# A change to a kernel

A Trainium2 kernel in Tile for eight cores. Each change is traced through the code before it is run; then its result is given, and at the end why.

## The inputs

From the reference program:

~~~python
D_MODEL = 1024
BATCH = 1
SEQ = 128
DEPTH = 1
DEC_BATCH = 1
DEC_SEQ = 1024
PAST_LEN = 128
GRID_W = 64
MIX_WIDTH = D_MODEL
POOL_WIDTH = MIX_WIDTH // 2
LRU_WIDTH = MIX_WIDTH - POOL_WIDTH
IN_WIDTH = POOL_WIDTH + 2 * LRU_WIDTH
POOL_WINDOWS = (2, 4, 8, 16)
POOL_GROUPS = len(POOL_WINDOWS)
POOL_GROUP_DIM = POOL_WIDTH // POOL_GROUPS
LRU_HEADS = 8
LRU_HEAD_DIM = LRU_WIDTH // LRU_HEADS
CONV_WIDTH = 4
CONV_LEFT = 2
LRU_C = 8.0
N_DIRS = 2
D_FF = ((8 * D_MODEL + 3 * 256 - 1) // (3 * 256)) * 256
N_MOD = 6
NORM_EPS = 1e-6
kernel_name = 'hymba_pool_rglru_prefix_dit_step'
_drawn_inputs = setup_float32
def setup_float32(seed: int = 0) -> dict:
    key = jax.random.key(0)
    ks = jax.random.split(key, 24)
    f32 = jnp.float32
    nrm = lambda k, shape, s: jax.random.normal(k, shape, f32) * s
    a0 = jax.random.uniform(ks[20], (DEPTH, N_DIRS, LRU_WIDTH), f32, minval=0.9, maxval=0.999)
    s0 = a0 ** (1.0 / LRU_C)
    lam = jnp.log(s0) - jnp.log1p(-s0)
    return {
        'x_prompt': nrm(ks[0], (BATCH, SEQ, D_MODEL), 1.0),
        'x_sample': nrm(ks[1], (DEC_BATCH, DEC_SEQ, D_MODEL), 1.0),
        'c': nrm(ks[2], (DEC_BATCH, D_MODEL), 1.0),
        'state_lru': nrm(ks[3], (DEC_BATCH, DEPTH, N_DIRS, LRU_WIDTH), 0.5),
        'c_ctx': nrm(ks[4], (D_MODEL,), 1.0),
        'w_mod': nrm(ks[5], (DEPTH, D_MODEL, N_MOD * D_MODEL), D_MODEL ** -0.5),
        'b_mod': nrm(ks[6], (DEPTH, N_MOD * D_MODEL), 0.01),
        'norm_mix_pre': 1.0 + nrm(ks[7], (DEPTH, D_MODEL), 0.05),
        'norm_mix_post': 1.0 + nrm(ks[8], (DEPTH, D_MODEL), 0.05),
        'norm_ffn_pre': 1.0 + nrm(ks[9], (DEPTH, D_MODEL), 0.05),
        'norm_ffn_post': 1.0 + nrm(ks[10], (DEPTH, D_MODEL), 0.05),
        'w_in': nrm(ks[11], (DEPTH, D_MODEL, IN_WIDTH), D_MODEL ** -0.5),
        'w_pool': nrm(ks[12], (DEPTH, POOL_GROUPS, POOL_GROUP_DIM, POOL_GROUP_DIM), POOL_GROUP_DIM ** -0.5),
        'pool_scale': 1.0 + nrm(ks[13], (DEPTH, POOL_WIDTH), 0.1),
        'conv_w': nrm(ks[14], (DEPTH, CONV_WIDTH, LRU_WIDTH), CONV_WIDTH ** -0.5),
        'conv_b': nrm(ks[15], (DEPTH, LRU_WIDTH), 0.01),
        'lru_w_a': nrm(ks[16], (DEPTH, N_DIRS, LRU_HEADS, LRU_HEAD_DIM, LRU_HEAD_DIM), LRU_HEAD_DIM ** -0.5),
        'lru_b_a': nrm(ks[17], (DEPTH, N_DIRS, LRU_WIDTH), 0.01),
        'lru_w_x': nrm(ks[18], (DEPTH, N_DIRS, LRU_HEADS, LRU_HEAD_DIM, LRU_HEAD_DIM), LRU_HEAD_DIM ** -0.5),
        'lru_b_x': nrm(ks[19], (DEPTH, N_DIRS, LRU_WIDTH), 0.01),
        'lru_lambda': lam,
        'w_out': nrm(ks[21], (DEPTH, MIX_WIDTH, D_MODEL), MIX_WIDTH ** -0.5),
        'w_ffn_in': nrm(ks[22], (DEPTH, D_MODEL, 2 * D_FF), D_MODEL ** -0.5),
        'w_ffn_out': nrm(ks[23], (DEPTH, D_FF, D_MODEL), D_FF ** -0.5),
    }
def setup_float32(seed=0):
    import zlib
    import numpy as np
    out = dict(_drawn_inputs(seed))
    spreads = {}
    factors = {'state_lru': 3.714,
     'b_mod': 3.214,
     'pool_scale': 2.99,
     'conv_b': 3.501,
     'lru_b_a': 45.719,
     'lru_b_x': 8.0}
    for name, (base, spread) in spreads.items():
        noise = np.random.default_rng([zlib.crc32(name.encode()), seed]).standard_normal(out[name].shape)
        drawn = base * np.exp(spread * noise) if base else spread * noise
        out[name] = __import__('jax').numpy.asarray(drawn.astype(out[name].dtype))
    for name, factor in factors.items():
        out[name] = (out[name] * factor).astype(out[name].dtype)
    return out
def setup_inputs():
    return {k: jnp.asarray(v).astype(jnp.bfloat16) for k, v in setup_float32(0).items()}
~~~

## The kernel

This version passes the check below. Parts that the changes do not touch are left out, as marked.

~~~python
from contextlib import ExitStack
import ml_dtypes
import numpy as np
from concourse import mybir
import concourse.bass as bass
from concourse.libnrt import (
    PhysicalAddress,
    get_dma_mask_from_physical,
    logical_to_physical_core_id,
)
from concourse.masks import make_identity
F = mybir.dt.float32
B = mybir.dt.bfloat16
AF = mybir.ActivationFunctionType
AL = mybir.AluOpType
G = [list(range(8))]
CORES = ("core_a", "core_b", "hbm")
WIN = (2, 4, 8, 16)
def input_shard_spec():
    return {
        "x_sample": (None, CORES, None),
        "state_lru": (None, None, None, CORES),
        "conv_w": (None, None, CORES),
        "conv_b": (None, CORES),
        "lru_w_a": (None, None, CORES, None, None),
        "lru_w_x": (None, None, CORES, None, None),
        "lru_b_a": (None, None, CORES),
        "lru_b_x": (None, None, CORES),
        "lru_lambda": (None, None, CORES),
        "w_ffn_out": (None, "hbm", None),
    }
def _target(arm, rank):
    lg = arm.logical - arm.logical % 8 + rank
    phys = logical_to_physical_core_id(lg, arm.node_id_4)
    pa = PhysicalAddress.from_phys(phys, node_id=arm.node_id_4)
    mask = get_dma_mask_from_physical(int(arm) % 128, phys)
    return dict(pid=pa.pnc, routing_id=pa.rid, dma_engine_mask=mask)
def _engines_from(arm, rank):
    lg = arm.logical - arm.logical % 8 + rank
    phys = logical_to_physical_core_id(lg, arm.node_id_4)
    return bin(get_dma_mask_from_physical(phys, int(arm) % 128)).count("1")
def _band(length):
    t = np.arange(length)
    m = np.zeros((length, len(WIN), length), np.float32)
    for g, w in enumerate(WIN):
        lo = np.maximum(t - w // 2, 0)
        hi = np.minimum(t + w - 1 - w // 2 + 1, length)
        for o in range(length):
            m[lo[o] : hi[o], g, o] = 1.0 / (hi[o] - lo[o])
            m[o, g, o] -= 1.0
    return m
def kernel(tc, ins, outs):
    nc = tc.nc
    ET = mybir.EngineType
    POOL = ET.Pool
# ... lines 56 to 66 left out
    bp_d = nc.inline_tensor(bp.astype(ml_dtypes.bfloat16), name="bp_tab")
    pid = nc.sync.partition_id()
    wstart = nc.sync.snap(pid * 37 // 20 * 8)
    with tc.manual_schedule(
        engines={ET.PE, ET.Activation, ET.DVE, ET.SP}
    ), tc.sbuf_pool(name="s", bufs=1) as P, tc.sbuf_pool(name="rot", bufs=3) as R, tc.psum_pool(
        name="ps", bufs=8
    ) as PS, tc.sbuf_pool(name="w", bufs=1) as W, ExitStack() as early:
        E = early.enter_context(tc.sbuf_pool(name="early", bufs=1))
        def psum(name, dt=F):
            return PS.tile([128, 512 if dt == F else 1024], dt, name=name, tag="ps")
        def after(dma, event):
            tc.add_manual_dep(
                dma.ins,
                event.ins.name,
                mybir.DependencyInfo(mybir.DependencyClass.Sync, mybir.DependencyReason.DATA),
                reason="pacing of bulk loads",
            )
        rowsA = E.tile([128, 128], B, name="rowsA")
        rowsB = E.tile([128, 128], B, name="rowsB")
        wm1 = E.tile([128, 8, 256], B, name="wm1")
        wm2 = E.tile([128, 8, 512], B, name="wm2")
        xs = P.tile([128, 1024], B, name="xs")
        xp = P.tile([48, 1024], B, name="xp")
        wx = W.tile([128, 8, 512], B, name="wx", offset=0)
        wg = W.tile([128, 8, 512], B, name="wg", offset=8192)
        wp = W.tile([128, 8, 512], B, name="wp", offset=16384)
        wo = P.tile([128, 8, 1024], B, name="wo")
        w1 = P.tile([128, 8, 2, 1408], B, name="w1")
        ident = P.tile([128, 128], B, name="ident")
        make_identity(nc, ident[:])
        ones = P.tile([128, 128], B, name="ones")
        nc.vector.memset(ones[:], 1.0)
        eps = P.tile([128, 1], F, name="eps")
        nc.vector.memset(eps[:], 1e-6)
        zero = P.tile([128, 128], B, name="zero")
        nc.vector.memset(zero[:], 0.0)
        dummy = P.tile([128, 1], F, name="dummy")
        ss = P.tile([128, 3], F, name="ss")
        nc.vector.memset(ss[:], 1.0)
        def preload(func):
            nc.scalar.activation(dummy[:], eps[:], func)
        scratch = psum("scratch")
        def warm(n):
            for _ in range(n):
                nc.tensor.matmul(
                    scratch[:, 0:256], zero[:], zero[:].unsqueeze(1).to_broadcast([128, 2, 128]),
                    start=True, stop=True,
                )
        LNEXP = "natural_log_exp_and_others"
        def vec(ap):
            return ap.rearrange("(k p) -> k p", p=128)
        nc.scalar.dma_start(out=rowsA[0:8, :], in_=vec(ins["c"][0]))
        nc.scalar.dma_start(out=rowsA[8:16, :], in_=vec(ins["c_ctx"]))
        preload(AF.Tanh)
        wmod = ins["w_mod"][0]
        def load_rows(dst, src, k0, k1):
            return nc.sync.dma_start(
                out=dst[:, k0:k1, :],
                in_=src[128 * k0 : 128 * k1].rearrange("(k p) c -> p k c", p=128),
            )
        wm1s = wmod[:, bass.ds(pid * 256, 256)]
        load_rows(wm1, wm1s, 0, 4)
        load_rows(wm1, wm1s, 4, 8)
        nc.sync.dma_start(out=xs[:], in_=ins["x_sample"][0])
        nc.sync.dma_start(out=xp[0:16], in_=ins["x_prompt"][0, bass.ds(pid * 16, 16), :])
# ... lines 133 to 136 left out
        wstage = E.tile([128, 2, 64], B, name="wstage")
# ... lines 138 to 151 left out
        wpool = P.tile([128, 4, 128], B, name="wpool")
        bandS = E.tile([128, 4, 128], B, name="bandS")
        bandP = E.tile([32, 4, 16], B, name="bandP")
# ... lines 155 to 162 left out
        wa = P.tile([128, 128], B, name="wa")
        wxg = P.tile([128, 128], B, name="wxg")
        xin = E.tile([64, 1160], B, name="xin")
# ... lines 166 to 168 left out
        vA = P.tile([128, 26], F, name="vA")
# ... lines 170 to 172 left out
        th = P.tile([128, 16], F, name="th")
        nc.scalar.activation(th[:], vA[:, 0:16], AF.Tanh, scale=0.5)
        nc.scalar.preload_act_table_set(LNEXP)
        sc = P.tile([128, 8, 2], B, name="sc")
# ... lines 177 to 184 left out
        def modulate(wm, n, bias, name):
            pmod = psum("pmod" + name)
            for i in range(n):
                for k in range(8):
                    nc.tensor.matmul(
                        pmod[:, 2 * i : 2 * i + 2],
                        wm[:, k, 128 * i : 128 * i + 128],
                        sc[:, k, :],
                        start=(k == 0),
                        stop=(k == 7),
                    )
            mine = P.tile([128, n, 2], F, name="mine" + name)
            nc.vector.scalar_tensor_tensor(
                mine[:],
                pmod[:, 0 : 2 * n].rearrange("p (i v) -> p i v", v=2),
                0.5,
                bias.unsqueeze(2).to_broadcast([128, n, 2]),
                AL.mult,
                AL.add,
            )
            every = P.tile([128, 8, 2 * n], F, name="every" + name)
            with tc.collective(
                replica_groups=G, shared_outs=[every[:]], sems=1
            ) as cc:
                inc = cc.remote_dma_broadcast_einops(
                    every[:],
                    mine[:].rearrange("p i v -> p (i v)"),
                    remote_sem=cc.sems[0],
                    repeat="R p f -> S p R f",
                )
                cc.wait_inc(cc.sems[0], inc, acquire=[every[:]])
            return every[:].rearrange("p r (i v) -> p (r i) v", v=2)
        xns = E.tile([128, 1024], B, name="xns")
        xnp = E.tile([48, 1024], B, name="xnp")
        rs = P.tile([128, 3], F, name="rs")
        rl = P.tile([128, 3], F, name="rl")
# ... lines 221 to 229 left out
        def rstd_tok(c):
            nc.scalar.activation(
                rl[:, c : c + 1], ss[:, c : c + 1], AF.Ln, scale=1.0 / 1024, bias=eps[:]
            )
            nc.scalar.activation(rs[:, c : c + 1], rl[:, c : c + 1], AF.Exp, scale=-0.5)
# ... lines 235 to 255 left out
        TOK = ((0, 128), (128, 144))
        hT = P.tile([128, 8, 176], B, name="hT")
        ptm = [psum(f"ptm{i}", B) for i in range(2)]
        def mslot(k):
            q = k if k < 3 else k - 3
            return ptm[k >= 3][:, 128 * q : 128 * q + 128]
# ... lines 262 to 271 left out
        A1 = P.tile([128, 8, 2], F, name="A1")
# ... lines 273 to 281 left out
        def modulated(dst, src, k, v, on_act):
            if on_act:
                nc.scalar.activation(
                    dst, src, AF.Identity, scale=A1[:, k, v : v + 1], bias=B1[:, k, v : v + 1]
                )
            else:
                nc.vector.tensor_scalar(
                    dst, src, A1[:, k, v : v + 1], B1[:, k, v : v + 1], AL.mult, AL.add
                )
        pv = ptp[:, 0:384].rearrange("p (k t) -> p k t", k=8)
        bc8 = [128, 8, 48]
        hq = E.tile([128, 8, 48], F, name="hq")
# ... lines 294 to 303 left out
        def proj(w, m, out):
            for k in range(8):
                nc.tensor.matmul(
                    out,
                    w[:, k, 128 * m : 128 * m + 128],
                    hT[:, k, 0:144],
                    start=(k == 0),
                    stop=(k == 7),
                )
        xsend = E.tile([64, 8, 144], B, name="xsend")
# ... lines 314 to 324 left out
        with tc.collective(replica_groups=G, shared_outs=[xin[:]], sems=1) as cc:
# ... lines 326 to 336 left out
            )
            cc.wait_inc(cc.sems[0], inc, acquire=[xin[:]])
        vB = P.tile([128, 41], F, name="vB")
        pB = psum("pB", B)
# ... lines 341 to 346 left out
        cw = P.tile([64, 4, 128], B, name="cw")
# ... lines 348 to 353 left out
        hba = P.tile([128, 2], F, name="hba")
        nc.vector.tensor_scalar(hba[:], vB[:, 32:34], 0.5, None, AL.mult)
        lam = vB[:, 34:35]
        e = P.tile([128, 6], F, name="e")
# ... lines 358 to 367 left out
        cl = P.tile([128, 2], F, name="cl")
# ... lines 369 to 384 left out
        for q in range(4):
            load_rows(wo, ins["w_out"][0], 2 * q, 2 * q + 2)
        wf = ins["w_ffn_in"][0]
        half = nc.sync.snap(pid % 2)
        MG = ((0, 256), (256, 256), (512, 256), (768, 256), (1024, 384))
        def load_w1(g, event=None):
            c0, n = MG[g]
            for s in range(2):
                d = nc.sync.dma_start(
                    out=w1[:, :, s, c0 : c0 + n],
                    in_=wf[:, bass.ds(half * 1408 + 2816 * s + c0, n)].rearrange(
                        "(k p) c -> p k c", p=128
                    ),
                )
                if event is not None:
                    after(d, event)
        load_w1(0)
        xb = P.tile([128, 1152], B, name="xb")
        thr = E.tile([128, 1152], F, name="thr")
        ix = E.tile([128, 1152], B, name="ix")
        a = E.tile([128, 1152], F, name="a")
        mu = E.tile([128, 1152], B, name="mu")
        tz = E.tile([128, 1152], B, name="tz")
        thi = E.tile([128, 1152], B, name="thi")
        aq = E.tile([128, 1152], B, name="aq")
        hs = E.tile([128, 1152], B, name="hs")
        warm(6)
        def conv(src0, c0, n):
            pc = psum("pc")
            for j in range(4):
                nc.tensor.matmul(
                    pc[:, 0:n],
                    cw[:, j, :],
# ... lines 418 to 420 left out
                )
            base, length = (0, 1024) if c0 < 1024 else (1024, 128)
            last = base + length - 1 - (c0 - base)
            bias = vB[:, 36:37]
            for sl, dst in (
                (slice(0, 64), xb[0:64, c0 : c0 + n]),
                (slice(64, 128), xb[64:128, last::-1][:, 0:n]),
# ... lines 428 to 446 left out
        def gates_ew(c0, n):
            cs = slice(c0, c0 + n)
            nc.vector.tensor_tensor(aq[:, cs], a[:, cs], a[:, cs], AL.mult)
            nc.vector.scalar_tensor_tensor(
                aq[:, cs], aq[:, cs], 1.0, tz[:, cs], AL.add, AL.mult
            )
            nc.vector.scalar_tensor_tensor(
                ix[:, cs], thi[:, cs], 1.0, xb[:, cs], AL.add, AL.mult
            )
# ... lines 456 to 459 left out
        un = E.tile([128, 2, 512], B, name="un")
# ... lines 461 to 484 left out
        mb = E.tile([128, 4, 144], B, name="mb")
        yp = P.tile([128, 4, 144], B, name="yp")
        for gp in range(2):
            pb = psum("pb")
            for j in range(2):
                g = 2 * gp + j
                gs = slice(128 * g, 128 * g + 128)
                nc.tensor.matmul(
                    pb[:, 144 * j : 144 * j + 128], un[:, 0, gs], bandS[:, g, :],
                    start=True, stop=True,
                )
                nc.tensor.matmul(
                    pb[:, 144 * j + 128 : 144 * j + 144], un[0:32, 1, gs], bandP[:, g, :],
                    start=True, stop=True,
                )
            nc.vector.tensor_copy(
                mb[:, 2 * gp : 2 * gp + 2, :], pb[:, 0:288].rearrange("p (j t) -> p j t", j=2)
            )
        for c0, n in ((1024, 128), (0, 512), (512, 512)):
            cs = slice(c0, c0 + n)
            nc.scalar.activation(mu[:, cs], aq[:, cs], AF.Sqrt, scale=0.25)
            if c0 == 512:
                m2v = modulate(wm2, 4, vB[:, 24:28], "b")
            nc.vector.tensor_tensor(ix[:, cs], ix[:, cs], mu[:, cs], AL.mult)
            init = {1024: 0.0, 0: vB[:, 35:36], 512: hs[:, 511:512]}[c0]
            nc.vector.tensor_tensor_scan(hs[:, cs], a[:, cs], ix[:, cs], init, AL.mult, AL.add)
        for gp in range(2):
            pw = psum("pw")
            for j in range(2):
                g = 2 * gp + j
                nc.tensor.matmul(
                    pw[:, 144 * j : 144 * j + 144], wpool[:, g, :], mb[:, g, :],
                    start=True, stop=True,
                )
            for j in range(2):
                g = 2 * gp + j
                nc.scalar.activation(
                    yp[:, g, :], pw[:, 144 * j : 144 * j + 144], AF.Copy,
                    scale=vB[:, 28 + g : 29 + g],
                )
        gl = P.tile([64, 8, 144], B, name="gl")
# ... lines 526 to 534 left out
        hsend = P.tile([64, 8, 144], B, name="hsend")
        nc.vector.tensor_tensor(
            hsend[:, :, 0:128],
            hs[0:64, 0:1024].rearrange("p (r t) -> p r t", r=8),
            hs[64:128, 1023::-1][:, 0:1024].rearrange("p (r t) -> p r t", r=8),
            AL.add,
        )
        nc.vector.tensor_tensor(
            hsend[:, :, 128:144],
            hs[0:64, 1024:1152].rearrange("p (r t) -> p r t", r=8),
            hs[64:128, 1151::-1][:, 0:128].rearrange("p (r t) -> p r t", r=8),
            AL.add,
        )
        hsl = P.tile([128, 1], F, name="hsl")
        nc.vector.tensor_copy(hsl[:], hs[:, 1151:1152])
        hin = P.tile([64, 8, 144], B, name="hin")
        with tc.collective(replica_groups=G, shared_outs=[hin[:]], sems=1) as cc:
            inc = cc.remote_dma_broadcast_einops(
                hin[:], hsend[:], remote_sem=cc.sems[0], rearrange="R p S f -> S p R f"
            )
            cc.wait_inc(cc.sems[0], inc, acquire=[hin[:]])
        mix = [psum(f"mix{i}") for i in range(3)]
        def mixap(m):
            return mix[m // 3][:, 144 * (m % 3) : 144 * (m % 3) + 144]
        for i in range(3):
            nc.tensor.matmul(
                mix[i][:, 0:432], zero[:], wo[:, i, 0:432], start=True, stop=False,
                skip_group_check=True,
            )
        for m in range(8):
            for g in range(4):
                nc.tensor.matmul(
                    mixap(m), wo[:, g, 128 * m : 128 * m + 128], yp[:, g, :],
                    start=False, stop=False, skip_group_check=True,
                )
        ptr = transposed(xs, xp, "ptr")
        xT = P.tile([128, 8, 144], B, name="xT")
        for h in range(2):
            nc.scalar.copy(
                xT[:, 4 * h : 4 * h + 4, :],
                ptr[h][:, 0:576].rearrange("p (k t) -> p k t", k=4),
            )
        nc.scalar.preload_act_table_set(LNEXP)
        warm(2)
        yl = P.tile([128, 4, 144], B, name="yl")
        hv = hin[:].rearrange("p (j b) t -> p b j t", b=2)
        for b in range(2):
            ev = nc.vector.tensor_tensor(
                yl[64 * b : 64 * b + 64], hv[:, b], glv[:, b], AL.mult
            )
            ev_yl = ev if b == 0 else ev_yl
        G1 = P.tile([128, 8, 2], F, name="G1")
        A2 = P.tile([128, 8, 2], F, name="A2")
        G2 = P.tile([128, 8, 2], F, name="G2")
        B2 = m2v[:, 8:16, :]
        def bc(lo):
            return vB[:, lo : lo + 8].unsqueeze(2).to_broadcast([128, 8, 2])
        nc.vector.tensor_tensor(G1[:], m2v[:, 0:8, :], bc(0), AL.mult)
        nc.vector.scalar_tensor_tensor(
            A2[:], m2v[:, 16:24, :], 1.0, bc(8), AL.add, AL.mult
        )
        nc.vector.tensor_tensor(G2[:], m2v[:, 24:32, :], bc(16), AL.mult)
        def expand(src, name):
            t = P.tile([128, 8, 144], B, name=name)
            for v, (lo, hi) in enumerate(TOK):
                after(
                    nc.gpsimd.tensor_copy(
                        t[:, :, lo:hi], src[:, :, v].unsqueeze(2).to_broadcast([128, 8, hi - lo])
                    ),
                    ev_yl,
                )
            return t
        A2e = expand(A2, "A2e")
        B2e = expand(B2, "B2e")
        load_w1(1, ev_yl)
        load_w1(2)
        sq = P.tile([128, 8, 144], B, name="sq")
        mg = P.tile([128, 8, 144], B, name="mg")
        PART = ((0, 3), (3, 3), (6, 2))
        for i, (m0, n) in enumerate(PART):
            for m in range(m0, m0 + n):
                for g in range(4):
                    nc.tensor.matmul(
                        mixap(m), wo[:, 4 + g, 128 * m : 128 * m + 128], yl[:, g, :],
                        start=False, stop=(g == 3), skip_group_check=True,
                    )
            src = mix[i][:, 0 : 144 * n].rearrange("p (k t) -> p k t", k=n)
            nc.scalar.activation(sq[:, m0 : m0 + n, :], src, AF.Square)
            for v, (lo, hi) in enumerate(TOK):
                nc.vector.tensor_tensor(
                    mg[:, m0 : m0 + n, lo:hi], src[:, :, lo:hi],
                    G1[:, m0 : m0 + n, v].unsqueeze(2).to_broadcast([128, n, hi - lo]), AL.mult,
                )
        def rstd_of(name):
            pss = psum("pss")
            for k in range(8):
                nc.tensor.matmul(
                    pss[:, 0:144], ones[:], sq[:, k, :], start=(k == 0), stop=(k == 7)
                )
            lg = P.tile([128, 144], F, name=name + "l")
            nc.scalar.activation(lg[:], pss[:, 0:144], AF.Ln, scale=1.0 / 1024, bias=eps[:])
            r = P.tile([128, 144], B, name=name)
            nc.scalar.activation(r[:], lg[:], AF.Exp, scale=-0.5)
            return r
        HK = ((0, 4), (4, 4))
        r1 = rstd_of("r1")
        warm(11)
        x1 = P.tile([128, 8, 144], B, name="x1")
        for k0, n in HK:
            ks = slice(k0, k0 + n)
            nc.vector.tensor_tensor(
                mg[:, ks], mg[:, ks], r1[:].unsqueeze(1).to_broadcast([128, n, 144]), AL.mult
            )
            nc.vector.tensor_tensor(x1[:, ks], mg[:, ks], xT[:, ks], AL.add)
            if k0 == 0:
                nc.scalar.activation(sq[:, ks], x1[:, ks], AF.Square)
            else:
                nc.vector.tensor_tensor(sq[:, ks], x1[:, ks], x1[:, ks], AL.mult)
        xA = mg
        nc.vector.tensor_tensor(xA[:], x1[:], A2e[:], AL.mult)
        r2 = rstd_of("r2")
        hh = P.tile([128, 2, 8, 144], B, name="hh")
        for k0, n in HK:
            ks = slice(k0, k0 + n)
            nc.vector.tensor_tensor(
                xA[:, ks], xA[:, ks], r2[:].unsqueeze(1).to_broadcast([128, n, 144]), AL.mult
            )
            nc.vector.tensor_tensor(hh[:, 0, ks], xA[:, ks], B2e[:, ks], AL.add)
        x1n = [P.tile([72, 1024], B, name=f"x1n{h}") for h in range(2)]
        for h in range(2):
            pxn = psum("pxn", B)
            for k in range(8):
                nc.tensor.transpose(
                    pxn[0:72, 128 * k : 128 * k + 128], x1[:, k, 72 * h : 72 * h + 72], ident[:]
                )
            nc.scalar.copy(x1n[h][:], pxn[0:72, 0:1024])
        preload(AF.Silu)
        def swap(dst, src, stream):
            with tc.collective(
                replica_groups=G, shared_outs=[dst], sems=1, stream=stream
            ) as cc:
                for arm in tc.SwitchCoreId([POOL], n=128):
                    t = _target(arm, (arm.logical % 8) ^ 1)
                    cc.remote_dma(dst, src, remote_sem=cc.sems[0], **t)
                    cc.wait_inc(
                        cc.sems[0],
                        _engines_from(arm, (arm.logical % 8) ^ 1),
                        acquire=[dst],
                    )
        swap(hh[:, 1], hh[:, 0], "swap1")
        G2e = expand(G2, "G2e")
        w2 = W.tile([128, 11, 1024], B, name="w2", offset=0)
        act = P.tile([128, 11, 2, 144], B, name="act")
        def ffn1(m, s, o0, o1, pu):
            for k in range(8):
                nc.tensor.matmul(
                    pu[:, 144 * o0 : 144 * o1],
                    w1[:, k, s, 128 * m : 128 * m + 128],
                    hh[:, o0:o1, k, :],
                    start=(k == 0),
                    stop=(k == 7),
                )
        def gated(m, pgu):
            sg = R.tile([128, 288], B, name="sg")
            ev = nc.scalar.activation(sg[:], pgu[0][:, 0:288], AF.Silu)
            nc.vector.tensor_tensor(
                act[:, m].rearrange("p o t -> p (o t)"), sg[:], pgu[1][:, 0:288], AL.mult
            )
            return ev
        first = [[psum("pgu") for s in range(2)] for m in range(3)]
        for o in range(2):
            for m in range(3):
                for s in range(2):
                    ffn1(m, s, o, o + 1, first[m][s])
        ev_sg = gated(0, first[0])
        gated(1, first[1])
        gated(2, first[2])
        load_w1(3, ev_sg)
        load_w1(4, ev_sg)
        for k0 in range(0, 11, 2):
            n = min(2, 11 - k0)
            nc.sync.dma_start(
                out=w2[:, k0 : k0 + n, :],
                in_=ins["w_ffn_out"][0, 128 * k0 : 128 * (k0 + n), :].rearrange(
                    "(k p) c -> p k c", p=128
                ),
            )
        early.close()
        L = early.enter_context(tc.sbuf_pool(name="late", bufs=1))
        gat = [L.tile([72, 8, 1024], B, name=f"gat{h}") for h in range(2)]
        fins = P.tile([128, 8], F, name="fins")
        with tc.collective(replica_groups=G, shared_outs=[fins[:]], sems=1) as cc:
            inc = cc.remote_dma_broadcast_einops(
                fins[:], hsl[:], remote_sem=cc.sems[0], repeat="R p f -> S p (R f)"
            )
            cc.wait_inc(cc.sems[0], inc, acquire=[fins[:]])
        for m in range(3, 11):
            pgu = [psum("pgu") for s in range(2)]
            for s in range(2):
                ffn1(m, s, 0, 2, pgu[s])
            gated(m, pgu)
            if m == 6:
                finb = P.tile([128, 8], B, name="finb")
                nc.vector.tensor_copy(finb[:], fins[:])
                pf = psum("pf", B)
                nc.tensor.transpose(pf[0:8, 0:128], finb[:], ident[:])
                fino = P.tile([8, 128], B, name="fino")
                nc.vector.tensor_copy(fino[:], pf[0:8, 0:128])
                nc.sync.dma_start(
                    out=outs[2][0, 0].rearrange("d (r c) -> r d c", r=8),
                    in_=fino[:].rearrange("r (d c) -> r d c", d=2),
                )
        fsend = [P.tile([128, 8, 72], B, name=f"fsend{h}") for h in range(2)]
        frecv = [P.tile([128, 8, 72], B, name=f"frecv{h}") for h in range(2)]
        def ffn2_mm(h, po, m0, j):
            for k in range(11):
                nc.tensor.matmul(
                    po[:, 144 * j : 144 * j + 144],
                    w2[:, k, 128 * (m0 + j) : 128 * (m0 + j) + 128],
                    act[:, k, :, 72 * h : 72 * h + 72],
                    start=(k == 0),
                    stop=(k == 10),
                )
        def ffn2(h, m0, n, between=None):
            po = psum("po")
            for j in range(n):
                ffn2_mm(h, po, m0, j)
                if between is not None and j == 0:
                    between()
            v = po[:, 0 : 144 * n].rearrange("p (k o t) -> p k o t", k=n, o=2)
            nc.scalar.copy(fsend[h][:, m0 : m0 + n, :], v[:, :, 1, :])
            return v[:, :, 0, :]
        ff = P.tile([128, 8, 72], F, name="ff")
        fg = P.tile([128, 8, 72], B, name="fg")
        sq3 = P.tile([128, 8, 72], B, name="sq3")
        res = [P.tile([72, 1024], B, name=f"res{h}") for h in range(2)]
        def combine(h, own):
            for (m0, n), po in zip(PART, own):
                ms = slice(m0, m0 + n)
                nc.vector.tensor_tensor(ff[:, ms], po, frecv[h][:, ms], AL.add)
                nc.scalar.activation(sq3[:, ms], ff[:, ms], AF.Square)
                nc.vector.tensor_tensor(
                    fg[:, ms], ff[:, ms], G2e[:, ms, 72 * h : 72 * h + 72], AL.mult
                )
        def finish(h):
            pst = psum("pst")
            pft = psum("pft", B)
            for k in range(8):
                nc.tensor.matmul(
                    pst[0:72, 0:1], sq3[:, k, :], ones[:, 0:1], start=(k == 0), stop=(k == 7)
                )
            for k in range(8):
                nc.tensor.transpose(
                    pft[0:72, 128 * k : 128 * k + 128], fg[:, k, :], ident[:]
                )
            r3 = P.tile([72, 2], F, name=f"r3{h}")
            nc.scalar.activation(
                r3[:, 0:1], pst[0:72, 0:1], AF.Ln, scale=1.0 / 1024, bias=eps[0:72]
            )
            nc.scalar.activation(r3[:, 1:2], r3[:, 0:1], AF.Exp, scale=-0.5)
            for c in range(2):
                cs = slice(512 * c, 512 * c + 512)
                nc.vector.scalar_tensor_tensor(
                    res[h][:, cs], pft[0:72, cs], r3[:, 1:2], x1n[h][:, cs], AL.mult, AL.add
                )
                if h == 1:
                    gather(h, cs, f"out{h}{c}")
            if h == 0:
                gather(0, slice(0, 1024), "out0")
        def gather(h, cs, stream):
            g = gat[h]
            with tc.collective(
                replica_groups=G, shared_outs=[g[:, :, cs]], sems=1, stream=stream
            ) as cc:
                for arm in tc.SwitchCoreId([POOL], n=128):
                    r = arm.logical % 8
                    if r:
                        t = _target(arm, 0)
                        cc.remote_dma(g[:, r, cs], res[h][:, cs], remote_sem=cc.sems[0], **t)
                    else:
                        cc.wait_entry_barrier(synchronizes=[])
                        cc.wait_inc(
                            cc.sems[0],
                            sum(_engines_from(arm, q) for q in range(1, 8)),
                            acquire=[g[:, :, cs]],
                        )
        ownA = [ffn2(0, m0, n) for m0, n in PART]
        swap(frecv[0][:], fsend[0][:], "swap2")
        nc.scalar.preload_act_table_set(LNEXP)
        ownB = [ffn2(1, *PART[0])]
        combine(0, ownA)
        ownB.append(ffn2(1, *PART[1], between=lambda: finish(0)))
        ownB.append(ffn2(1, *PART[2]))
        swap(frecv[1][:], fsend[1][:], "swap3")
        combine(1, ownB)
        finish(1)
        ys = outs[1][0].rearrange("(r p) c -> p r c", p=128)
        yq = outs[0][0].rearrange("(r p) c -> p r c", p=16)
        with tc.If(pid == 0):
            nc.sync.dma_start(out=ys[0:72, 0, :], in_=res[0][:])
            nc.sync.dma_start(out=ys[0:72, 1:8, :], in_=gat[0][:, 1:8, :])
            nc.sync.dma_start(out=ys[72:128, 0, :], in_=res[1][0:56, :])
            nc.sync.dma_start(out=yq[:, 0, :], in_=res[1][56:72, :])
            for c in range(2):
                cs = slice(512 * c, 512 * c + 512)
                nc.sync.dma_start(out=ys[72:128, 1:8, cs], in_=gat[1][0:56, 1:8, cs])
                nc.sync.dma_start(out=yq[:, 1:8, cs], in_=gat[1][56:72, 1:8, cs])
~~~

## The check

Each version is built for the chip and then run in the instruction-level simulator with its race detector on. The run must end, and the outputs must be finite and agree with the reference within bounds. A version can fail by a data race, a semaphore race, a deadlock, NaN or inf, wrong values, a read of memory that it has not written, or a refusal by the build. The simulator fills memory that was never written with NaN and refuses most reads of bytes that still belong to an earlier tile. Tile gives a tile its slot at its first write; tiles of one tag take their slots in the order in which the code first writes them, while other ready work may be reordered; a deadlock over slots is found when the kernel is built.

## Change 1, to the kernel above

~~~diff
--- before.py
+++ after.py
@@ -27,7 +27,6 @@
         "lru_b_a": (None, None, CORES),
         "lru_b_x": (None, None, CORES),
         "lru_lambda": (None, None, CORES),
-        "w_ffn_out": (None, "hbm", None),
     }
 def _target(arm, rank):
     lg = arm.logical - arm.logical % 8 + rank
@@ -91,7 +90,7 @@
         wx = W.tile([128, 8, 512], B, name="wx", offset=0)
         wg = W.tile([128, 8, 512], B, name="wg", offset=8192)
         wp = W.tile([128, 8, 512], B, name="wp", offset=16384)
-        wo = P.tile([128, 8, 1024], B, name="wo")
+        wo = W.tile([128, 8, 1024], B, name="wo", offset=24576)
         w1 = P.tile([128, 8, 2, 1408], B, name="w1")
         ident = P.tile([128, 128], B, name="ident")
         make_identity(nc, ident[:])
@@ -106,8 +105,8 @@
         nc.vector.memset(ss[:], 1.0)
         def preload(func):
             nc.scalar.activation(dummy[:], eps[:], func)
-        scratch = psum("scratch")
         def warm(n):
+            scratch = psum("scratch")
             for _ in range(n):
                 nc.tensor.matmul(
                     scratch[:, 0:256], zero[:], zero[:].unsqueeze(1).to_broadcast([128, 2, 128]),
@@ -539,7 +538,7 @@
             hs[64:128, 1023::-1][:, 0:1024].rearrange("p (r t) -> p r t", r=8),
             AL.add,
         )
-        nc.vector.tensor_tensor(
+        ev_hs = nc.vector.tensor_tensor(
             hsend[:, :, 128:144],
             hs[0:64, 1024:1152].rearrange("p (r t) -> p r t", r=8),
             hs[64:128, 1151::-1][:, 0:128].rearrange("p (r t) -> p r t", r=8),
@@ -575,7 +574,7 @@
                 ptr[h][:, 0:576].rearrange("p (k t) -> p k t", k=4),
             )
         nc.scalar.preload_act_table_set(LNEXP)
-        warm(2)
+        warm(7)
         yl = P.tile([128, 4, 144], B, name="yl")
         hv = hin[:].rearrange("p (j b) t -> p b j t", b=2)
         for b in range(2):
@@ -606,7 +605,7 @@
             return t
         A2e = expand(A2, "A2e")
         B2e = expand(B2, "B2e")
-        load_w1(1, ev_yl)
+        load_w1(1, ev_hs)
         load_w1(2)
         sq = P.tile([128, 8, 144], B, name="sq")
         mg = P.tile([128, 8, 144], B, name="mg")
@@ -659,15 +658,15 @@
             nc.vector.tensor_tensor(
                 xA[:, ks], xA[:, ks], r2[:].unsqueeze(1).to_broadcast([128, n, 144]), AL.mult
             )
-            nc.vector.tensor_tensor(hh[:, 0, ks], xA[:, ks], B2e[:, ks], AL.add)
-        x1n = [P.tile([72, 1024], B, name=f"x1n{h}") for h in range(2)]
-        for h in range(2):
+            ev_hh = nc.vector.tensor_tensor(hh[:, 0, ks], xA[:, ks], B2e[:, ks], AL.add)
+        x1n = [P.tile([48, 1024], B, name=f"x1n{h}") for h in range(3)]
+        for h in range(3):
             pxn = psum("pxn", B)
             for k in range(8):
                 nc.tensor.transpose(
-                    pxn[0:72, 128 * k : 128 * k + 128], x1[:, k, 72 * h : 72 * h + 72], ident[:]
-                )
-            nc.scalar.copy(x1n[h][:], pxn[0:72, 0:1024])
+                    pxn[0:48, 128 * k : 128 * k + 128], x1[:, k, 48 * h : 48 * h + 48], ident[:]
+                )
+            nc.scalar.copy(x1n[h][:], pxn[0:48, 0:1024])
         preload(AF.Silu)
         def swap(dst, src, stream):
             with tc.collective(
@@ -683,8 +682,9 @@
                     )
         swap(hh[:, 1], hh[:, 0], "swap1")
         G2e = expand(G2, "G2e")
-        w2 = W.tile([128, 11, 1024], B, name="w2", offset=0)
-        act = P.tile([128, 11, 2, 144], B, name="act")
+        w2 = W.tile([128, 22, 1024], B, name="w2", offset=0)
+        act = P.tile([128, 2, 11, 144], B, name="act")
+        actr = P.tile([128, 11, 144], B, name="actr")
         def ffn1(m, s, o0, o1, pu):
             for k in range(8):
                 nc.tensor.matmul(
@@ -698,7 +698,10 @@
             sg = R.tile([128, 288], B, name="sg")
             ev = nc.scalar.activation(sg[:], pgu[0][:, 0:288], AF.Silu)
             nc.vector.tensor_tensor(
-                act[:, m].rearrange("p o t -> p (o t)"), sg[:], pgu[1][:, 0:288], AL.mult
+                act[:, :, m, :],
+                sg[:].rearrange("p (o t) -> p o t", o=2),
+                pgu[1][:, 0:288].rearrange("p (o t) -> p o t", o=2),
+                AL.mult,
             )
             return ev
         first = [[psum("pgu") for s in range(2)] for m in range(3)]
@@ -709,30 +712,37 @@
         ev_sg = gated(0, first[0])
         gated(1, first[1])
         gated(2, first[2])
-        load_w1(3, ev_sg)
-        load_w1(4, ev_sg)
-        for k0 in range(0, 11, 2):
-            n = min(2, 11 - k0)
-            nc.sync.dma_start(
-                out=w2[:, k0 : k0 + n, :],
-                in_=ins["w_ffn_out"][0, 128 * k0 : 128 * (k0 + n), :].rearrange(
-                    "(k p) c -> p k c", p=128
-                ),
-            )
+        load_w1(3, ev_hh)
+        load_w1(4)
+        for o in range(2):
+            r0 = half * 1408 if o == 0 else 1408 - half * 1408
+            for q in range(4):
+                nc.sync.dma_start(
+                    out=w2[:, 11 * o : 11 * o + 11, 256 * q : 256 * q + 256],
+                    in_=ins["w_ffn_out"][
+                        0, bass.ds(r0, 1408), 256 * q : 256 * q + 256
+                    ].rearrange("(k p) c -> p k c", p=128),
+                )
         early.close()
         L = early.enter_context(tc.sbuf_pool(name="late", bufs=1))
-        gat = [L.tile([72, 8, 1024], B, name=f"gat{h}") for h in range(2)]
+        gat = [L.tile([48, 7, 1024], B, name=f"gat{h}") for h in range(3)]
+        for h in range(3):
+            after(nc.gpsimd.memset(gat[h][:, 6, 0:1], 0.0), ev_sg)
         fins = P.tile([128, 8], F, name="fins")
         with tc.collective(replica_groups=G, shared_outs=[fins[:]], sems=1) as cc:
             inc = cc.remote_dma_broadcast_einops(
                 fins[:], hsl[:], remote_sem=cc.sems[0], repeat="R p f -> S p (R f)"
             )
             cc.wait_inc(cc.sems[0], inc, acquire=[fins[:]])
+        SEND = {5: 0, 9: 6, 10: 10}
         for m in range(3, 11):
             pgu = [psum("pgu") for s in range(2)]
             for s in range(2):
                 ffn1(m, s, 0, 2, pgu[s])
             gated(m, pgu)
+            if m in SEND:
+                sl = slice(SEND[m], m + 1)
+                swap(actr[:, sl], act[:, 1, sl], f"act{m}")
             if m == 6:
                 finb = P.tile([128, 8], B, name="finb")
                 nc.vector.tensor_copy(finb[:], fins[:])
@@ -744,63 +754,54 @@
                     out=outs[2][0, 0].rearrange("d (r c) -> r d c", r=8),
                     in_=fino[:].rearrange("r (d c) -> r d c", d=2),
                 )
-        fsend = [P.tile([128, 8, 72], B, name=f"fsend{h}") for h in range(2)]
-        frecv = [P.tile([128, 8, 72], B, name=f"frecv{h}") for h in range(2)]
-        def ffn2_mm(h, po, m0, j):
-            for k in range(11):
-                nc.tensor.matmul(
-                    po[:, 144 * j : 144 * j + 144],
-                    w2[:, k, 128 * (m0 + j) : 128 * (m0 + j) + 128],
-                    act[:, k, :, 72 * h : 72 * h + 72],
-                    start=(k == 0),
-                    stop=(k == 10),
-                )
-        def ffn2(h, m0, n, between=None):
-            po = psum("po")
-            for j in range(n):
-                ffn2_mm(h, po, m0, j)
-                if between is not None and j == 0:
-                    between()
-            v = po[:, 0 : 144 * n].rearrange("p (k o t) -> p k o t", k=n, o=2)
-            nc.scalar.copy(fsend[h][:, m0 : m0 + n, :], v[:, :, 1, :])
-            return v[:, :, 0, :]
-        ff = P.tile([128, 8, 72], F, name="ff")
-        fg = P.tile([128, 8, 72], B, name="fg")
-        sq3 = P.tile([128, 8, 72], B, name="sq3")
-        res = [P.tile([72, 1024], B, name=f"res{h}") for h in range(2)]
-        def combine(h, own):
-            for (m0, n), po in zip(PART, own):
-                ms = slice(m0, m0 + n)
-                nc.vector.tensor_tensor(ff[:, ms], po, frecv[h][:, ms], AL.add)
-                nc.scalar.activation(sq3[:, ms], ff[:, ms], AF.Square)
-                nc.vector.tensor_tensor(
-                    fg[:, ms], ff[:, ms], G2e[:, ms, 72 * h : 72 * h + 72], AL.mult
-                )
-        def finish(h):
-            pst = psum("pst")
-            pft = psum("pft", B)
-            for k in range(8):
-                nc.tensor.matmul(
-                    pst[0:72, 0:1], sq3[:, k, :], ones[:, 0:1], start=(k == 0), stop=(k == 7)
-                )
-            for k in range(8):
+        nc.scalar.preload_act_table_set(LNEXP)
+        res = [P.tile([48, 1024], B, name=f"res{h}") for h in range(3)]
+        fg = [P.tile([128, 8, 48], B, name=f"fg{h}") for h in range(3)]
+        sq3 = [P.tile([128, 8, 48], B, name=f"sq3{h}") for h in range(3)]
+        def ffn2(h, po, m, k0, k1, fresh):
+            j = m % 4
+            ts = slice(48 * h, 48 * h + 48)
+            for k in range(k0, k1):
+                nc.tensor.matmul(
+                    po[:, 48 * j : 48 * j + 48],
+                    w2[:, k, 128 * m : 128 * m + 128],
+                    act[:, 0, k, ts] if k < 11 else actr[:, k - 11, ts],
+                    start=fresh and k == k0,
+                    stop=(k == 21),
+                    skip_group_check=not fresh,
+                )
+        def scaled(h, b, po):
+            ms = slice(4 * b, 4 * b + 4)
+            v = po[:, 0:192].rearrange("p (k t) -> p k t", k=4)
+            nc.scalar.activation(sq3[h][:, ms], v, AF.Square)
+            nc.vector.tensor_tensor(
+                fg[h][:, ms], v, G2e[:, ms, 48 * h : 48 * h + 48], AL.mult
+            )
+        def stat(h, pst, b):
+            for k in range(4 * b, 4 * b + 4):
+                nc.tensor.matmul(
+                    pst[0:48, 0:1], sq3[h][:, k, :], ones[:, 0:1], start=(k == 0), stop=(k == 7)
+                )
+        def to_tokens(h, pft, b):
+            for k in range(4 * b, 4 * b + 4):
                 nc.tensor.transpose(
-                    pft[0:72, 128 * k : 128 * k + 128], fg[:, k, :], ident[:]
-                )
-            r3 = P.tile([72, 2], F, name=f"r3{h}")
+                    pft[0:48, 128 * k : 128 * k + 128], fg[h][:, k, :], ident[:]
+                )
+        def finish(h, pst, pft, pieces):
+            r3 = P.tile([48, 2], F, name=f"r3{h}")
             nc.scalar.activation(
-                r3[:, 0:1], pst[0:72, 0:1], AF.Ln, scale=1.0 / 1024, bias=eps[0:72]
+                r3[:, 0:1], pst[0:48, 0:1], AF.Ln, scale=1.0 / 1024, bias=eps[0:48]
             )
             nc.scalar.activation(r3[:, 1:2], r3[:, 0:1], AF.Exp, scale=-0.5)
             for c in range(2):
                 cs = slice(512 * c, 512 * c + 512)
                 nc.vector.scalar_tensor_tensor(
-                    res[h][:, cs], pft[0:72, cs], r3[:, 1:2], x1n[h][:, cs], AL.mult, AL.add
-                )
-                if h == 1:
+                    res[h][:, cs], pft[0:48, cs], r3[:, 1:2], x1n[h][:, cs], AL.mult, AL.add
+                )
+                if pieces == 2:
                     gather(h, cs, f"out{h}{c}")
-            if h == 0:
-                gather(0, slice(0, 1024), "out0")
+            if pieces == 1:
+                gather(h, slice(0, 1024), f"out{h}")
         def gather(h, cs, stream):
             g = gat[h]
             with tc.collective(
@@ -810,7 +811,7 @@
                     r = arm.logical % 8
                     if r:
                         t = _target(arm, 0)
-                        cc.remote_dma(g[:, r, cs], res[h][:, cs], remote_sem=cc.sems[0], **t)
+                        cc.remote_dma(g[:, r - 1, cs], res[h][:, cs], remote_sem=cc.sems[0], **t)
                     else:
                         cc.wait_entry_barrier(synchronizes=[])
                         cc.wait_inc(
@@ -818,24 +819,46 @@
                             sum(_engines_from(arm, q) for q in range(1, 8)),
                             acquire=[g[:, :, cs]],
                         )
-        ownA = [ffn2(0, m0, n) for m0, n in PART]
-        swap(frecv[0][:], fsend[0][:], "swap2")
-        nc.scalar.preload_act_table_set(LNEXP)
-        ownB = [ffn2(1, *PART[0])]
-        combine(0, ownA)
-        ownB.append(ffn2(1, *PART[1], between=lambda: finish(0)))
-        ownB.append(ffn2(1, *PART[2]))
-        swap(frecv[1][:], fsend[1][:], "swap3")
-        combine(1, ownB)
-        finish(1)
+        po = [psum("po") for b in range(2)]
+        for b in range(2):
+            nc.tensor.matmul(
+                po[b][:, 0:192], zero[:], w1[:, 0, 0, 0:192], start=True, stop=False,
+                skip_group_check=True,
+            )
+        for k0, k1 in ((0, 11), (11, 22)):
+            for m in range(8):
+                ffn2(0, po[m // 4], m, k0, k1, False)
+                if k1 == 22 and m % 4 == 3:
+                    scaled(0, m // 4, po[m // 4])
+        for h in (1, 2):
+            prev = (psum("pst"), psum("pft", B))
+            last = (psum("pst"), psum("pft", B)) if h == 2 else None
+            for b in range(2):
+                po = psum("po")
+                for m in range(4 * b, 4 * b + 4):
+                    ffn2(h, po, m, 0, 22, True)
+                    if m == 1:
+                        for bb in range(2):
+                            stat(h - 1, prev[0], bb)
+                            to_tokens(h - 1, prev[1], bb)
+                        finish(h - 1, *prev, 1)
+                    if m == 5 and h == 2:
+                        stat(2, last[0], 0)
+                        to_tokens(2, last[1], 0)
+                scaled(h, b, po)
+        stat(2, last[0], 1)
+        to_tokens(2, last[1], 1)
+        finish(2, *last, 2)
         ys = outs[1][0].rearrange("(r p) c -> p r c", p=128)
         yq = outs[0][0].rearrange("(r p) c -> p r c", p=16)
         with tc.If(pid == 0):
-            nc.sync.dma_start(out=ys[0:72, 0, :], in_=res[0][:])
-            nc.sync.dma_start(out=ys[0:72, 1:8, :], in_=gat[0][:, 1:8, :])
-            nc.sync.dma_start(out=ys[72:128, 0, :], in_=res[1][0:56, :])
-            nc.sync.dma_start(out=yq[:, 0, :], in_=res[1][56:72, :])
+            for h in range(2):
+                ts = slice(48 * h, 48 * h + 48)
+                nc.sync.dma_start(out=ys[ts, 0, :], in_=res[h][:])
+                nc.sync.dma_start(out=ys[ts, 1:8, :], in_=gat[h][:])
+            nc.sync.dma_start(out=ys[96:128, 0, :], in_=res[2][0:32, :])
+            nc.sync.dma_start(out=yq[:, 0, :], in_=res[2][32:48, :])
             for c in range(2):
                 cs = slice(512 * c, 512 * c + 512)
-                nc.sync.dma_start(out=ys[72:128, 1:8, cs], in_=gat[1][0:56, 1:8, cs])
-                nc.sync.dma_start(out=yq[:, 1:8, cs], in_=gat[1][56:72, 1:8, cs])
+                nc.sync.dma_start(out=ys[96:128, 1:8, cs], in_=gat[2][0:32, :, cs])
+                nc.sync.dma_start(out=yq[:, 1:8, cs], in_=gat[2][32:48, :, cs])
~~~

### Trace

1. The diff, in order.
- Spec: `w_ffn_out` is no longer split, so each core holds [1, 2816, 1024].
- `wo`: from P to W at offset 24576. `warm` takes a "ps" tile per call.
- `ev_hs` names the second hsend add. `warm(2)` becomes `warm(7)`. `load_w1(1)` waits on `ev_hs`.
- `ev_hh` is named. `x1n` becomes three [48,1024] tiles.
- `w2` grows to 22 row blocks, `act` is reordered, `actr` is new.
- `gated` writes a three-dimensional view. `load_w1(3)` waits on `ev_hh`. The w2 loads become 2×4 column blocks.
- `gat` becomes three [48,7,1024] tiles, each with a Pool memset. Three `act` swaps are added.
- The tail runs three 48-token pieces with whole-K sums. `fsend`, `frecv`, `ff`, `combine` and two swaps go. The output slices change.

2. Does each core load the right rows of w_ffn_out? With `half` = 0, o=0 reads rows 0..1407 and o=1 reads 1408..2815; with `half` = 1 the starts are 1408 and 0. Both end by 2816. w1's columns use `half * 1408`, so act's block k matches w2's block k. `swap(actr[:, sl], act[:, 1, sl], ...)` sends act computed from the peer's `hh[:, 1]`, so actr holds the peer's feature half for local tokens, matching w2 blocks 11..21. `1408 - half * 1408` is a new expression form with correct arithmetic.

3. W overlap. w2 takes 22·2048 = 45056 B from 0, over wx, wg, wp (to 24576) and wo (24576..40960). Could w2's loads hit wo while `mix` reads it? wo's last matmuls come before x1, hh, and the SP loads in trace order. The w2 tile overlaps declared tiles of W, and its first write must wait for their releases, the same tracked handoff that wx to wp need. SP waiting there holds nothing that mix needs: wo and w1 groups 0..2 were queued earlier.

4. Space, in bytes per partition, with 32 B padding. P's printed tiles sum to about 117504, R is 1728, W 45056, E about 50720, late 3·14336 = 43008. If every P tile were counted beside E, the total is 215008 against 208 KiB = 212992, taken as the approximate limit.

5. That sum must be corrected for lifetime. `fins`, `finb`, `fino` (320), `res` (6144), `fg` and `sq3` (4608) and `r3` (96), 11168 B, first appear after `early.close()`. Up to the close: 106336 + 1728 + 45056 + 50720 = 203840, below the limit. After it: 117504 + 1728 + 45056 + 43008 = 207296, also below. Eight slots in `gat` would give 213440, above it; seven fit. A builder that reserves all of P from the start would refuse; the printed lines do not settle this. It stays a modest risk.

6. PSUM slots. `scratch` was one bank held from the first burst to the last; now it is used by one burst and released, with no reader. At `warm(7)` the live tiles are three mix, two ptr and the scratch: six of eight. In the tail the first writes run: po0, po1 (h=0), po (h=1,b=0), pst0, pft0, po (b=1), po (h=2,b=0), pst1, pft1, po (b=1), pst2, pft2. Even under strict rotation, the ninth needs po0, read by `scaled(0,0)`; the eleventh needs the third, read by `scaled(1,0)`; the twelfth needs pst0, read by `finish(0)`. All those readers are traced earlier on ACT and DVE. Does any await a later matmul? finish(0) needs only stat and to_tokens for piece 0, already issued. No cycle.

7. Accumulation. h=0 shares a bank among four columns groups left open over two k passes. The zero matmul covers 0:192 with `start=True`, setting bits over a zero product (w1 group 0 is loaded and finite); all later matmuls have start=False, so they add. For h=1,2 each group starts at k=0 and finishes at k=21 before the next in that bank. The Trainium skill's PSUM page says first_mm clears bits, not data, so finished columns survive. pst2 stays open across other work, but in its own bank: b=0 starts, b=1 ends at k=7. Closed.

8. Data of the pieces. po[:, 48j] with j = m % 4 matches `ms` in `scaled`; G2e's token slice is 48h. The old sum own + received is now one K sum of 22 blocks. pft row t, block k gives features 128k. `x1n[h]` transposes the same 48 tokens. PSUM operands: one tensor input each in `scaled` and finish; all start at partition 0.

9. Act swaps. m=5 sends 0..5, m=9 sends 6..9, m=10 sends 10: all 11 blocks, after `gated(m)` writes them. Destinations are disjoint, streams and semaphores separate, and each acquires its slice before ffn2 reads k≥11. Pool order is identical on both peers, and act does not depend on actr, so neither blocks the other.

10. Gather and memset. Ranks 1..7 write slots 0..6, fully covering gat. The memset writes slot 6, column 0, on every core: can it land after rank 7's data? It waits on `ev_sg`, far ahead; then `shared_outs=[g[:, :, cs]]` covers column 0 for each tile's first gather, so the collective's readiness must follow it. For c=1 of h=2 the bytes are disjoint. `sum(_engines_from...)` still counts seven senders.

11. Outputs: tokens 0..47, 48..95, then res[2][0:32] = 96..127 and [32:48] = the 16 prompt rows. All rows are covered. LNEXP loads after the last Silu and before Square, Ln, Exp. `ev_hs` and `ev_hh` precede their loads without any reverse edge.

12. Ranking: no certain fault was found. The riskiest new access is w2 over wo, closed by the W pool's declared offsets and release tracking; beside it stand the space total and the gat memset, closed by `shared_outs`. The forecast is a pass.

Verdict before the run: it passes the check (chance of passing: 79 in 100).

### Result

The version was refused by the build.

~~~text
ValueError: Not enough space for pool "early" with 49.53125 kb per partition, max_allocated=0 in MemoryType.SB. There was 47.40625 kb per partition left
Pool allocated at kernel.py:88
~~~

## Trying a fix

Step 5 names this refusal as a risk: P is reserved whole. Pool "early" needs 49.53125 kb (50720 B), 47.40625 kb (48544 B) is left, so 2176 B are missing. `wo` now in W beside the doubled `w2` sets it off. `res`, 6144 B and first written after `early.close()`, belongs in "late".

~~~diff
--- before.py
+++ after.py
@@ -756,5 +756,5 @@
                 )
         nc.scalar.preload_act_table_set(LNEXP)
-        res = [P.tile([48, 1024], B, name=f"res{h}") for h in range(3)]
+        res = [L.tile([48, 1024], B, name=f"res{h}") for h in range(3)]
         fg = [P.tile([128, 8, 48], B, name=f"fg{h}") for h in range(3)]
         sq3 = [P.tile([128, 8, 48], B, name=f"sq3{h}") for h in range(3)]
~~~

P shrinks by 6144 B, so 54688 B are left for "early", which needs 50720. "late" grows from 43008 to 49152 B and also fits. `res` now lies on bytes of early tiles; its first write must wait for their last uses, all traced earlier, and its sends and stores come before the pool closes. The main risk is a fault that the refusal hid, such as the register expression `1408 - half * 1408`, the `gat` memset or the open sums. Chance of passing: 77 in 100.

The patched version passed the check.

The run confirms that the pools fit and the check's other tests pass; the patched version was not run on a chip. The patch cures the fault and gives up none of the change. `fg` and `sq3` could move likewise. The try's "`wo` now in W beside the doubled `w2` sets it off" is false: `w2` at offset 0 covers `wo`, and that move alone adds nothing to P and W together.

## Why change 1 failed

The rule, which the refusal's arithmetic and the passing run bear out: a pool is charged its whole size while it is open, tiles first written after `early.close()` included.

E itself did not change. W went from 24576 to 45056 B through `w2 = W.tile([128, 22, 1024], ...)`. P lost 16384 by moving `wo`, 4608 with `fsend` and `frecv`, and 2304 with `ff`; it gained 3168 for `actr`, 2048 each for `x1n` and `res`, 1152 each for `fg` and `sq3`, and 32 for `r3`: net minus 13696. Growth is 6784 B: 4096 from `w2` reaching past the end of `wo` at 40960, and 2688 from the other tiles of P. The earlier kernel had 4608 B to spare, and that protected it.

The Trainium skill's SBUF page gives about 208 KiB usable per partition. Taking about 212,800 B as usable, the 2176 B missing in the refusal agree with step 4's 215008.

On a chip. The build refuses this version, so no program exists and nothing reaches a chip.

The trace in hindsight. Step 5 went wrong. Step 4 had reached the deciding sum, "the total is 215008 against 208 KiB = 212992", and step 5 withdrew it as "corrected for lifetime", taking 11168 B out of P until the close. It assumed, without a supporting line, that a pool's size grows only as its tiles first appear in the code.

The code spoke against that. `P` is opened in the `with` before `E` and stays open to the end, and `res`, `fg` and `fins` are `P.tile` calls. Only E is closed and replaced by L. With the late tiles excluded, about 59712 B would have been left and E would fit.

The byte counts of the printed tiles were right. Step 5 named the danger, that a builder reserving all of P would refuse, and step 12 then reduced it to a "space total" beside other risks; its forecast of a pass, which rests on step 5, is false. The patched version changes only the pool of `res`, and its pass bears out the forecast of steps 2, 3, 6, 7 and 10 for the change's rows, overlap, slots, sums and memset under the check.

To carry over. When a change adds or enlarges tiles in pools that stay open, add each open pool at its full size, tiles created later included, against the 208 KiB per partition; a tile first written after a pool closes can go into the pool that takes its place.
